# Hybrid layer: S5, cross-attention, SSD mixing and a gated feed-forward network

A Trainium2 kernel in Tile, and a series of changes to it. Each change is traced through the code, then its result is given.

The kernel computes most of its matrix products on TensorE as three passes over high and low float32r parts, which `split_into` makes from raw weight tiles (`wr`, three slots) into rings of six `wh` and six `wl` tiles. `wino_run` forms pairs of output blocks from seven products each and calls `tick()` after every product, so that side generators such as `s5_params` and `mem_work` advance between products. Short-lived tiles share the four `ev` slots of the `ep` pool, and the last pair of the first phase stays in `a1_last` until `finish()` has drained the side work. `s5_params` records its vector operations in `held_ops` and then issues them a few per step. Tile tracks data dependencies, and slot releases per tile, and the `InOrder` wrappers add an issue order on an engine where they are switched on.

## The inputs

The reference program's inputs, by name, type and shape:

~~~text
x: float32 [1, 1024, 1024]
mem: float32 [1, 256, 1024]
norm_mix: float32 [1, 1024]
w_in: float32 [1, 1024, 9760]
s5_lambda_re: float32 [1, 64, 64]
s5_lambda_im: float32 [1, 64, 64]
s5_log_dt: float32 [1, 64]
s5_b_re: float32 [1, 64, 64, 16]
s5_b_im: float32 [1, 64, 64, 16]
s5_c_re: float32 [1, 64, 16, 64]
s5_c_im: float32 [1, 64, 16, 64]
s5_d: float32 [1, 1024]
w_a_val: float32 [1, 1024, 1024]
w_a_gate: float32 [1, 1024, 1024]
m2_conv_w: float32 [1, 4, 3072]
m2_conv_b: float32 [1, 3072]
m2_dt_bias: float32 [1, 32]
m2_a_log: float32 [1, 32]
m2_d: float32 [1, 32]
m2_norm: float32 [1, 2048]
w_b: float32 [1, 2048, 1024]
norm_mem: float32 [1, 1024]
w_kv: float32 [1, 1024, 1024]
w_c: float32 [1, 512, 1024]
w_out: float32 [1, 1024, 1024]
norm_ffn: float32 [1, 1024]
w_up: float32 [1, 1024, 5632]
ffn_conv_w: float32 [1, 3, 5632]
ffn_conv_b: float32 [1, 5632]
w_down: float32 [1, 2816, 1024]
norm_final: float32 [1024]
~~~

## The kernel

This version passes the check below. Parts that the changes do not touch are left out, as marked.

~~~python
from collections import deque
from contextlib import ExitStack
import concourse.bass as bass
import concourse.tile as tile
from concourse import mybir
from concourse._compat import with_exitstack
F32 = mybir.dt.float32
F32R = mybir.dt.float32r
I32 = mybir.dt.int32
AF = mybir.ActivationFunctionType
ALU = mybir.AluOpType
AX = mybir.AxisListType
PSUM = bass.MemoryType.PSUM
DRAM = bass.MemoryType.DRAM
P = 128
T = 1024
D = 1024
HALF = 512
KD = D // P
MEM = 256
EPS = 1e-6
DFF = 2816
NFF = DFF // P
C_U, C_Z, C_X, C_DT, C_Q, C_G = 0, 1024, 3072, 6144, 6176, 6688
NCH = 8
GELU_C = 0.7978845608028654
LOG2E = 1.4426950408889634
MAGIC = 12582912.0
class InOrder:
    def __init__(self, tc, engine):
        self.tc, self.engine, self.on, self.prev = tc, engine, False, None
    def _put(self, r):
        if self.on and self.prev is not None:
            self.tc.add_manual_dep(r.ins, self.prev.name,
                                   mybir.DependencyInfo(mybir.DependencyClass.NoSync, mybir.DependencyReason.SCHED_ONLY),
                                   reason="order")
        self.prev = r.ins
    def __getattr__(self, name):
        f = getattr(self.engine, name)
        def put(*args, **kw):
            r = f(*args, **kw)
            self._put(r)
            return r
        return put
@with_exitstack
def hybrid_layer(ctx: ExitStack, tc: tile.TileContext, a: dict, out: bass.AP):
    nc = tc.nc
    V, S, G, TE, SY = (InOrder(tc, e) for e in (nc.vector, nc.scalar, nc.gpsimd, nc.tensor, nc.sync))
# ... lines 49 to 51 left out
    def pool(name, bufs=1, side="left", space=None):
        kw = {} if space is None else {"space": space}
        if space is None:
            kw["reuse_waits"] = "tile"
            kw["side"] = side
        return tc.tile_pool(name=name, bufs=bufs, **kw)
    rp = ctx.enter_context(pool("align", side="right"))
    def pad(pl, nbytes):
        nc.gpsimd.memset(pl.tile([P, nbytes // 4], F32, name="pad"), 0.0)
# ... lines 61 to 64 left out
    ctx.callback(lambda: banks.close())
    def set_banks(name, n_g, n_s, g_last=False):
        nonlocal banks, pg, ps, ps2
        banks.close()
        banks = ExitStack()
        def psum(nm, bufs):
            return banks.enter_context(pool(nm + name, bufs=bufs, space=PSUM))
        ps2 = None if n_g else [psum(f"p{n}", 4) for n in range(2)]
        pg = psum("pg", 2) if n_g and not g_last else None
        ps = psum("ps", n_s) if n_g else ps2[0]
        if g_last:
            pg = psum("pg", 2)
# ... lines 77 to 79 left out
    def dram(name, shape):
        return dp.tile(shape, F32, name=name)
    ident, tri, ones = (rp.tile([P, 136 if n == "ones" else P], F32, name=n) for n in ("ident", "tri", "ones"))
    ones = ones[:, 0:P]
    dtb, alog, drow = (rp.tile([P, 32], F32, name=n) for n in ("dtb", "alog", "drow"))
    dcol = rp.tile([P, 16], F32, name="dcol")
# ... lines 86 to 90 left out
    held_ops = {"on": False, "ops": []}
    def later(f, *args):
        if held_ops["on"]:
            held_ops["ops"].append(lambda: f(*args))
        return held_ops["on"]
    def vcopy(o, i):
        if not later(vcopy, o, i):
            V.tensor_copy(o, i)
    def tt(o, i0, i1, op, e=V):
        if later(tt, o, i0, i1, op, e):
            return
        e.tensor_tensor(out=o, in0=i0, in1=i1, op=op)
    def ts(o, i0, s1, op0, s2=None, op1=None, e=V):
        if later(ts, o, i0, s1, op0, s2, op1, e):
            return
        if s2 is None:
            e.tensor_scalar(out=o, in0=i0, scalar1=s1, scalar2=None, op0=op0)
        else:
            e.tensor_scalar(out=o, in0=i0, scalar1=s1, scalar2=s2, op0=op0, op1=op1)
    def stt(o, i0, s, i1, op0, op1):
        if later(stt, o, i0, s, i1, op0, op1):
            return
        V.scalar_tensor_tensor(out=o, in0=i0, scalar=s, in1=i1, op0=op0, op1=op1)
    def copy(o, i, scale=1.0):
        S.activation(out=o, in_=i, func=AF.Copy, scale=scale)
    def split_into(h, l, src, scale=None, e=V):
        copy(h, src, 1.0 if scale is None else scale)
        if scale is None:
            tt(l, src, h.bitcast(F32), ALU.subtract, e)
        else:
            stt(l, src, scale, h.bitcast(F32), ALU.mult, ALU.subtract)
    def bc(ap, n):
        return ap.unsqueeze(len(ap.shape)).to_broadcast(list(ap.shape) + [n])
    def rsqrt(dst, ss, n, scale, tp):
        v = tp.tile([P, n], F32, tag="rs_v", name="rs_v", bufs=2)
        w = tp.tile([P, n], F32, tag="rs_w", name="rs_w", bufs=2)
        yi = tp.tile([P, n], I32, tag="rs_i", name="rs_i", bufs=2)
        ts(v, ss, scale, ALU.mult, EPS, ALU.add)
        ts(yi, v.bitcast(I32), 1, ALU.logical_shift_right)
        ts(yi, yi, -1.0, ALU.mult, float(0x5F3759DF), ALU.add)
        y = yi.bitcast(F32)
        for it in range(3):
            tt(w, y, y, ALU.mult)
            stt(w, w, -0.5, v, ALU.mult, ALU.mult)
            o = dst if it == 2 else y
            stt(o, w, 1.5, y, ALU.add, ALU.mult)
    def exp_small(o, xin, scr):
        t, n, r, q, ni = scr
        ni = ni.bitcast(I32)
        ts(t, xin, -87.0, ALU.max, 88.0, ALU.min)
        ts(n, t, LOG2E, ALU.mult, MAGIC, ALU.add)
        ts(n, n, -MAGIC, ALU.add)
        stt(r, n, -0.693359375, t, ALU.mult, ALU.add)
        stt(r, n, 2.12194440e-4, r, ALU.mult, ALU.add)
        ts(q, r, 1.0 / 5040, ALU.mult)
        for c in (1.0 / 720, 1.0 / 120, 1.0 / 24, 1.0 / 6, 0.5, 1.0):
            stt(q, q, c, r, ALU.add, ALU.mult)
        ts(n, n, 8388608.0, ALU.mult, 127.0 * 8388608.0, ALU.add)
        vcopy(ni, n)
        stt(o, q, 1.0, ni.bitcast(F32), ALU.add, ALU.mult)
    RING, RAWS = 6, 3
    RATE_S5, RATE_ATT, RATE_SSD = 1.0, 2.2, 1.75
    SSD_LAG = (7, 1)
    S5_LAG = (2, 1.5, 2, 0.5, 2, 3.5)
    U_PLAIN, FF_PLAIN = 4, 3
    G_S5, G_ATT, G_SSD = range(0, 9), range(9, 12), range(12, 24)
    def win(c0, m=P):
        return ("p", "w_in", 0, KD, c0, m)
    u_pairs = [(("w_in", C_U + m * P), ("w_in", C_U + (m + 1) * P)) for m in range(U_PLAIN, 8, 2)]
    u_outs = [(("u", m), ("u", m + 1)) for m in range(U_PLAIN, 8, 2)]
    xz = [(("x", 16 + 2 * m), ("x", 17 + 2 * m)) for m in range(4)] + [(("x", m), ("z", m)) for m in range(16)]
# ... lines 162 to 173 left out
    jobs += [("p", "w_b", pr * 1024, KD, m * P, P) for pr in range(2) for m in range(8)]
    jobs += [("o", nq, kk) for nq in range(4) for kk in range(2)]
    for j in range(FF_PLAIN):
        jobs += [("p", "w_up", 0, KD, j * P, P), ("p", "w_up", 0, KD, (NFF + j) * P, P)]
    jobs += [("w", p) for p in ff_pairs]
    PRODS = {"P1": ("A11", "B11"), "P2": ("A12", "B21"), "P6": ("S2", "T2"), "P5": ("S1", "T1"),
             "P7": ("S3", "T3"), "P3": ("S4", "B22"), "P4": ("A22", "T4")}
    NK = NFF // 2
    A_AT = {n: i for i, n in enumerate(("A11", "S3", "A12", "A22", "S2", "S4", "S1"))}
    T_AT = {n: i for i, n in enumerate(("T1", "T2", "T3", "T4"))}
    dents = [(p, k) for p in PRODS for k in range(NK)]
    on_pool = set()
# ... lines 186 to 194 left out
    rawt, sums, ready = {}, {}, []
    pos = {"raw": 0, "freed": 0, "ent": 0, "use": 0}
    def w_raw():
        n, r = raw_list[pos["raw"]]
        pos["raw"] += 1
        jb = jobs[n]
        if jb[0] == "p":
            _, nm, r0, nk, c0, m = jb
            shape = [P, nk, m]
        elif jb[0] == "w":
            nm, c0 = jb[1][r]
            r0, nk, m, shape = 0, KD, P, [P, KD, P]
        else:
            nm, r0, nk, c0, m, shape = "w_out", jb[2] * HALF, 4, jb[1] * 256, 256, [P, 4, 256]
        t = wp.tile(shape, F32, tag="wr", name="wr", bufs=RAWS)
        SY.dma_start(out=t, in_=a[nm][0][r0:r0 + nk * P, c0:c0 + m].rearrange("(k p) c -> p k c", p=P))
        rawt[n, r] = t
    def raw(n, r):
        while (n, r) not in rawt:
            w_raw()
        return rawt[n, r]
    def w_ent():
        n, e = ents[pos["ent"]]
        pos["ent"] += 1
        jb = jobs[n]
        if jb[0] == "w":
            if e == "A12":
                r1, r2 = raw(n, 0), raw(n, 1)
                sm = {k: wns[0].tile([P, 4, P], F32, tag="wS", name="wS", bufs=5) for k in ("S1", "S2", "S3", "S4")}
                tt(sm["S1"], r2[:, 0:4, :], r2[:, 4:8, :], ALU.add, G)
                tt(sm["S2"], sm["S1"], r1[:, 0:4, :], ALU.subtract, G)
                tt(sm["S3"], r1[:, 0:4, :], r2[:, 0:4, :], ALU.subtract, G)
                tt(sm["S4"], r1[:, 4:8, :], sm["S2"], ALU.subtract, G)
                sums[n] = sm
            src = {"A11": lambda: raw(n, 0)[:, 0:4, :], "A12": lambda: raw(n, 0)[:, 4:8, :],
                   "A22": lambda: raw(n, 1)[:, 4:8, :]}.get(e, lambda: sums[n][e])()
            pos["freed"] += 2 * (e == "A22")
            if e == "S3":
                sums.pop(n)
        elif jb[0] == "p":
            src = raw(n, 0)[:, 4 * e:4 * e + 4, :]
            pos["freed"] += e == jb[3] // 4 - 1
        else:
            src = raw(n, 0)[:, 2 * e:2 * e + 2, :]
            pos["freed"] += e
        shape = list(src.shape)
        h = wp.tile(shape, F32R, tag="wh", name="wh", bufs=RING)
        l = wp.tile(shape, F32R, tag="wl", name="wl", bufs=RING)
        split_into(h, l, src, e=G if jobs[n] in on_pool else V)
        ready.append((n, e, h, l))
# ... lines 245 to 268 left out
    def finish():
        while side:
            step()
    def delay(n, fn):
        late.append([n, fn])
# ... lines 274 to 284 left out
    def flush():
        while late:
            late.pop(0)[1]()
    def mm3(o, pairs, first=True, last=True, again=False):
        n = len(pairs)
        for i, (ah, al, bh, bl) in enumerate(pairs):
            TE.matmul(o, ah, bh, start=first and i == 0, stop=False, skip_group_check=again)
            TE.matmul(o, ah, bl, start=False, stop=False, skip_group_check=again)
            TE.matmul(o, al, bh, start=False, stop=last and i == n - 1, skip_group_check=again)
    def gemm_fm(job, mv, by_rows=False):
# ... lines 295 to 297 left out
        o = pg.tile([P, T], F32, tag="g", name="g")
# ... lines 299 to 305 left out
    def gemm_first(js, mv):
        es = [[take(jb, e, live=2 * n + e) for e in range(2)] for n, jb in enumerate(js)]
        os_ = []
        for n in range(len(js)):
            os_.append(pg.tile([P, T], F32, tag="g", name="g") if n < 2 else
                       [ps.tile([P, HALF], F32, tag="s", name="g3") for hf in range(2)])
# ... lines 312 to 318 left out
    def gemm_halves(job, mv, epi):
        nk, m = job[3], job[5]
        es = [take(job, e, live=e) for e in range(nk // 4)]
        for hf in range(2):
            o = pg.tile([P, HALF], F32, tag="gh", name="gh")
# ... lines 324 to 328 left out
    def wino_run(pairs, ops, epi, last=None):
        def prod(o, job, e, op, first):
            h, l = take(job, e)
            bh, bl = ops[op]
            mm3(o, [(h[:, k, :], l[:, k, :], bh[:, k, :], bl[:, k, :]) for k in range(4)], first=first, again=not first)
            tick()
        def sc():
            return wns[0].tile([P, HALF], F32, tag="sc", name="sc", bufs=3)
# ... lines 337 to 339 left out
        for n, jb in enumerate(("w", p) for p in pairs):
            ps = ps2[n % 2]
            A, B, C, E = (ps2[(n + 1) % 2].tile([P, HALF], F32, tag="s", name="w" + k) for k in "ABCE")
            s1, s2 = sc(), sc()
            keep = last is not None and n == len(pairs) - 1
            ua, ub = ((ep if keep else wns[0]).tile([P, T], F32, tag="ev" if keep else "uu", name=u, bufs=4)
# ... lines 346 to 358 left out
            prod(A, jb, "S3", "T3", False)
            tt(ub[:, hi], ub[:, hi], A, ALU.add)
            tt(ub[:, lo], ub[:, lo], A, ALU.add)
            if keep:
                last.append((n, ua, ub))
            else:
                epi(n, ua, ub)
        TE.on = False
    def wino_prep(b0, b1, t12, t3, t4, tmp, spill=None):
        for k in range(4):
# ... lines 369 to 371 left out
            for o, (h, l), kk in ((b11, b0, k), (b12, b1, k), (b21, b0, 4 + k), (b22, b1, 4 + k)):
                tt(o, h[:, kk, :].bitcast(F32), l[:, kk, :].bitcast(F32), ALU.add, G if kk < 4 else V)
            if spill is not None:
                SY.dma_start(out=spill[k], in_=b12)
            tt(t1, b12, b11, ALU.subtract)
            tt(b12, b22, b12, ALU.subtract)
            tt(t2, b22, t1, ALU.subtract)
            tt(t4[k], b21, t2, ALU.subtract)
            split_into(t12[0][:, k, :], t12[1][:, k, :], t1)
            split_into(t12[0][:, 4 + k, :], t12[1][:, 4 + k, :], t2)
            split_into(t3[0][:, k, :], t3[1][:, k, :], b12)
            yield
    def wino_ops(b0, b1, t12, t3):
        def part(t, i):
            return tuple(x[:, 4 * i:4 * i + 4, :] for x in t)
        return {"B11": part(b0, 0), "B21": part(b0, 1), "T4": part(b1, 0), "B22": part(b1, 1),
                "T1": part(t12, 0), "T2": part(t12, 1), "T3": t3}
    def open_wn(es, side="left"):
        wns.append(es.enter_context(pool("wn", side=side)))
        es.callback(wns.clear)
    def stash4():
        t = [ep.tile([P, T], F32, tag="ev", name="t4", bufs=4) for _ in range(2)]
        return [t[k // 2][:, k % 2 * HALF:(k % 2 + 1) * HALF] for k in range(4)]
    def uu_tmp():
        return wns[0].tile([P, T], F32, tag="uu", name="uut", bufs=4)
    def gain_row(v, gp):
        t = gp if isinstance(gp, bass.AP) else gp.tile([P, D], F32, tag="gain", name="gain")
        SY.dma_start(out=t, in_=v.partition_broadcast(P))
        return t
    def norm_x(xt, gain, hp_, bufs):
        ss = cp.tile([P, 1], F32, tag="nss", name="nss", bufs=2)
        rs = cp.tile([P, 1], F32, tag="nrs", name="nrs", bufs=2)
        hx = hp_.tile([P, D], F32, tag="ev", name="hx", bufs=bufs)
# ... lines 405 to 411 left out
    def norm_T(hx, dh, dl):
        for kq in range(2):
            pt = ps.tile([P, 4, P], F32, tag="s", name="pt")
            for k in range(4):
                TE.transpose(pt[:, k, :], hx[:, (kq * 4 + k) * P:(kq * 4 + k + 1) * P], ident)
            split_into(dh[:, kq * 4:kq * 4 + 4, :], dl[:, kq * 4:kq * 4 + 4, :], pt)
    def hl_tile(pl, shape, bufs, tag="hl"):
        h = pl.tile(shape, F32R, tag=tag + "H", name=tag + "H", bufs=bufs)
        l = pl.tile(shape, F32R, tag=tag + "L", name=tag + "L", bufs=bufs)
        return h, l
    stage_a = ExitStack()
    hp = stage_a.enter_context(pool("hT", side="right"))
    hB = [hl_tile(hp, [P, KD, HALF], 2) for _ in range(2)]
    s5e = ExitStack()
    s5p = s5e.enter_context(pool("s5p"))
    a1 = ExitStack()
    open_wn(a1)
    htp = a1.enter_context(pool("hTw", side="right"))
    t12 = hl_tile(htp, [P, KD, HALF], 1, "t12")
    t3 = hl_tile(htp, [P, 4, HALF], 1, "t3")
    gmix = [(wns[0].tile([P, 4, P], F32, tag="wS", name="gmix", bufs=5).rearrange("p k t -> p (k t)"),
             slice(n * HALF, (n + 1) * HALF)) for n in range(2)]
    xts = [(ep if i < 4 else wns[0]).tile([P, D], F32, tag="ev" if i < 4 else "uu", name="xt", bufs=4) for i in range(8)]
    for t, s in gmix:
        S.dma_start(out=t[0:1, :], in_=a["norm_mix"][0][s].unsqueeze(0))
    for i in range(8):
        SY.dma_start(out=xts[i], in_=x[i * P:(i + 1) * P, :])
        if i > 2 and i < 3 + RAWS:
            w_raw()
    sqd = pg.tile([P, T], F32, tag="g", name="sqd")
    dgs = wns[0].tile([P, 4, P], F32, tag="sc", name="dgs", bufs=3)
    def x_sq(i, ss, c):
        S.activation(out=sqd, in_=xts[i], func=AF.Square, accum_out=ss[:, c:c + 1])
    def x_rs(n):
        return (cp.tile([P, n], F32, tag="nss" + t, name="nss" + t, bufs=2) for t in "01")
    def x_T(i):
        hf, ii = divmod(i, 4)
        o = slice(ii * P, ii * P + P)
        for kq in range(2):
            pt = ps.tile([P, 4, P], F32, tag="s", name="pt")
            for k in range(4):
                xk = xts[i][:, (kq * 4 + k) * P:(kq * 4 + k + 1) * P]
                if hf == 0:
                    TE.matmul(pt[:, k, :], xk, dgs[:, ii, :], start=True, stop=True)
                else:
                    TE.transpose(pt[:, k, :], xk, ident)
            split_into(hB[hf][0][:, kq * 4:kq * 4 + 4, o], hB[hf][1][:, kq * 4:kq * 4 + 4, o], pt)
    def x_gain(i):
        for t, s in gmix:
            tt(xts[i][:, s], xts[i][:, s], t, ALU.mult)
    for e in (V, S, G, TE):
        e.on = True
    for t, s in gmix:
        gp = ps.tile([P, HALF], F32, tag="s", name="gps")
        TE.matmul(gp, ones[0:1, :], t[0:1, :], start=True, stop=True)
        V.tensor_copy(t, gp)
    for b in range(2):
        ss, rs = x_rs(2)
        for i in range(2):
            x_sq(2 * b + i, ss, i)
        for i in range(2):
            if b == 0 or i == 0:
                x_gain(2 * b + i)
            if i == 0:
                rsqrt(rs, ss, 2, 1.0 / D, cp)
                for j in range(2):
                    ts(dgs[:, 2 * b + j, :], ident, rs[:, j:j + 1], ALU.mult)
    for i in range(4):
        x_T(i)
        if i == 0:
            x_gain(3)
# ... lines 483 to 485 left out
    for e in (V, S, G, TE):
        e.on = False
    ss, rs = x_rs(4)
    for i in range(4):
        x_sq(4 + i, ss, i)
    rsqrt(rs, ss, 4, 1.0 / D, cp)
    for i in range(4):
        for t, s in gmix:
            stt(xts[4 + i][:, s], xts[4 + i][:, s], rs[:, i:i + 1], t, ALU.mult, ALU.mult)
        x_T(4 + i)
    def mv_h(k, hf):
        return hB[hf][0][:, k, :], hB[hf][1][:, k, :]
    def columns(name, rows, scale=None):
        n = sum(r.shape[0] for r in rows)
        st = ep.tile([P, P], F32, tag="ev", name="colst", bufs=4)
# ... lines 501 to 504 left out
        pt = ps.tile([P, P], F32, tag="s", name="colps")
        TE.transpose(pt[:, 0:n], st[0:n, :], ident[0:n, 0:n])
        t = cp.tile([P, n], F32, name=name)
# ... lines 508 to 512 left out
    def chan(v):
        return v.rearrange("(m p) -> m p", p=P)
# ... lines 515 to 533 left out
    def cmul(o_r, o_i, ar_, ai_, br_, bi_, t1, t2, e=V):
        tt(t1, ar_, br_, ALU.mult, e)
        tt(t2, ai_, bi_, ALU.mult, e)
        tt(o_r, t1, t2, ALU.subtract, e)
        tt(t1, ar_, bi_, ALU.mult, e)
        tt(t2, ai_, br_, ALU.mult, e)
        tt(o_i, t1, t2, ALU.add, e)
    NP = 32
    keep = s5p.tile([P, 1 + 14, NP], F32, name="s5keep")
    r8, er, ei = keep[:, 0, :], keep[:, 1:8, :], keep[:, 8:15, :]
    pwr, pwi, pfr, pfi = (s5p.tile([P, NP, 8], F32, name="s5" + n) for n in ("pwr", "pwi", "pfr", "pfi"))
    dk = s5p.tile([32, NP], F32, name="s5dk")
    def s5_params():
        st0 = ep.tile([NP, 3 * P + 34], F32, tag="ev", name="s5stg", bufs=4)
# ... lines 548 to 556 left out
        pt = ps.tile([P, 4, 32], F32, tag="s", name="s5pt")
# ... lines 558 to 561 left out
        scr = ep.tile([P, 30, NP], F32, tag="ev", name="s5scr", bufs=4)
        it = iter(range(30))
        def small():
            return scr[:, next(it), :]
# ... lines 566 to 568 left out
        V.tensor_copy(dk, pt[0:32, 3, :])
        yield
        held_ops["on"] = True
        ex = [small() for _ in range(5)]
        dt, mag, t1, t2, t3, t4 = (small() for _ in range(6))
        exp_small(dt, ld, ex)
        tt(t1, lr, dt, ALU.mult)
        exp_small(mag, t1, ex)
        th, kq, r = small(), small(), small()
# ... lines 578 to 587 left out
        ts(t1, t1, -MAGIC, ALU.add)
        m4, am, ck, sk = (small() for _ in range(4))
        stt(m4, t1, -4.0, kq, ALU.mult, ALU.add)
        ts(am, m4, -1.0, ALU.mult)
        tt(am, am, m4, ALU.max)
        ts(ck, am, -1.0, ALU.mult, 1.0, ALU.add)
        ts(sk, am, -1.0, ALU.mult, 2.0, ALU.add)
        tt(sk, sk, m4, ALU.mult)
        r2, sn, cs = small(), small(), small()
# ... lines 597 to 604 left out
        ts(cs, cs, 1.0, ALU.add)
        ec, esn = small(), small()
        cmul(ec, esn, cs, sn, ck, sk, t1, t2)
        def recip(t):
            if not later(recip, t):
                V.reciprocal(out=t, in_=t)
        def unit(c_, s_):
            tt(t1, c_, c_, ALU.mult)
            tt(t2, s_, s_, ALU.mult)
            tt(t1, t1, t2, ALU.add)
            ts(t1, t1, -0.5, ALU.mult, 1.5, ALU.add)
            tt(c_, c_, t1, ALU.mult)
            tt(s_, s_, t1, ALU.mult)
        ar, ai, fr, fi = pwr[:, :, 0], pwi[:, :, 0], pfr[:, :, 7], pfi[:, :, 7]
        tt(ar, mag, ec, ALU.mult)
        tt(ai, mag, esn, ALU.mult)
        den, am1 = small(), small()
        tt(t1, lr, lr, ALU.mult)
        tt(t2, li, li, ALU.mult)
        tt(den, t1, t2, ALU.add)
        recip(den)
        ts(am1, ar, -1.0, ALU.add)
        tt(t1, am1, lr, ALU.mult)
        tt(t2, ai, li, ALU.mult)
        tt(t1, t1, t2, ALU.add)
        tt(fr, t1, den, ALU.mult)
        tt(t1, ai, lr, ALU.mult)
        tt(t2, am1, li, ALU.mult)
        tt(t1, t1, t2, ALU.subtract)
        tt(fi, t1, den, ALU.mult)
        big = [scr[:, i:i + 4, :].rearrange("p a j -> p (a j)") for i in (3, 17)]
        def powers(pr, pi, d0, s0, n, k):
            b1, b2 = (b[:, 0:NP * n].rearrange("p (j t) -> p j t", t=n) for b in big)
            cmul(pr[:, :, d0:d0 + n], pi[:, :, d0:d0 + n], pr[:, :, s0:s0 + n], pi[:, :, s0:s0 + n],
                 bc(pwr[:, :, k - 1], n), bc(pwi[:, :, k - 1], n), b1, b2)
        for k in (1, 2, 4):
            powers(pwr, pwi, k, 0, k, k)
        for d0, k in ((6, 1), (4, 2), (0, 4)):
            powers(pfr, pfi, d0, d0 + k, k, k)
        tt(r8, mag, mag, ALU.mult)
        tt(r8, r8, r8, ALU.mult)
        tt(r8, r8, r8, ALU.mult)
        unit(ec, esn)
        for _ in range(2):
            cmul(t3, t4, ec, esn, ec, esn, t1, t2)
            unit(t3, t4)
            vcopy(ec, t3)
            vcopy(esn, t4)
        cmul(er[:, 0, :], ei[:, 0, :], ec, esn, ec, esn, t1, t2)
        unit(er[:, 0, :], ei[:, 0, :])
        for k in range(1, 7):
            cmul(er[:, k, :], ei[:, k, :], er[:, k - 1, :], ei[:, k - 1, :],
                 er[:, k - 1, :], ei[:, k - 1, :], t1, t2)
            unit(er[:, k, :], ei[:, k, :])
        held_ops["on"] = False
        while held_ops["ops"]:
            for f in held_ops["ops"][:3]:
                f()
            del held_ops["ops"][:3]
            yield
    s5_end = []
    def s5_work():
        with ExitStack() as es:
            sp = es.enter_context(pool("s5"))
            Tz = sp.tile([P, 16, NCH, 16], F32, name="s5T")
            G.memset(Tz, 0.0)
            bd = sp.tile([P, 2, NCH, 2, 16], F32, name="s5bd")
            G.memset(bd, 0.0)
            Hr = sp.tile([P, 8, P], F32, name="s5Hr")
            Hi = sp.tile([P, 8, P], F32, name="s5Hi")
# ... lines 675 to 678 left out
            def wt():
                return sp.tile([P, 8, P], F32, tag="w", name="s5w", bufs=2)
            def fl(t, s0, n):
                return t.rearrange("p j s k -> p j (s k)")[:, :, s0 * 16:(s0 + n) * 16]
            def loads(q):
                jj = slice(8 * q, 8 * q + 8)
                bcraw = ep.tile([P, 512], F32, tag="ev", name="s5bc", bufs=4)
# ... lines 686 to 693 left out
                U = sp.tile([P, 16, P], F32, tag="U", name="s5U", bufs=2)
# ... lines 695 to 709 left out
            def b_maps(jj, braw):
                BAr = sp.tile([P, 8, 8, 16], F32, tag="BAr", name="s5BAr")
                BAi = sp.tile([P, 8, 8, 16], F32, tag="BAi", name="s5BAi")
# ... lines 713 to 718 left out
            def c_transpose(craw):
                cps = ps.tile([P, 2, 8, 16], F32, tag="s", name="s5cps")
# ... lines 721 to 724 left out
            def c_maps(jj, cps):
                CAr = sp.tile([P, 8, 9, 16], F32, tag="CAr", name="s5CAr")
                CAi = sp.tile([P, 8, 9, 16], F32, tag="CAi", name="s5CAi")
# ... lines 728 to 731 left out
            def b_transpose(BA):
                BT = []
                for src, nm in zip(BA, ("BTr", "BTi")):
                    dst = sp.tile([P, 8, P], F32, tag=nm, name="s5" + nm)
                    for hh in range(2):
                        bps = ps.tile([P, 4, P], F32, tag="s", name="s5bps")
# ... lines 738 to 742 left out
            def lag_maps(q, CA):
                ksq = kS[q % 2]
                ktw = wt()
                for hh in range(2):
                    kps = ps.tile([32, 4, P], F32, tag="s", name="s5kps")
# ... lines 748 to 752 left out
                    KT = ktw[0:32, 4 * hh:4 * hh + 4, :]
                    copy(KT, kps)
                    dg = sp.tile([32, 4, 16], F32, tag="dg", name="s5dg")
# ... lines 756 to 763 left out
            def phases(jj):
                Rr = sp.tile([P, 8, P], F32, tag="Rr", name="s5Rr")
                Ri = sp.tile([P, 8, P], F32, tag="Ri", name="s5Ri")
                G.memset(Rr[:, :, 0:1], 1.0)
                G.memset(Ri[:, :, 0:1], 0.0)
                return Rr, Ri
            def double(R, jj, ks):
                Rr, Ri = R
                for k in ks:
                    n = 1 << k
                    tmp = sp.tile([P, 8, 64], F32, tag="ph", name="s5ph")[:, :, 0:n]
# ... lines 775 to 782 left out
            def sums(hh, BT, U):
                s_ = []
                for nm, bt in zip(("s5sr", "s5si"), BT):
                    o = ps.tile([P, 4, P], F32, tag="s", name=nm)
# ... lines 787 to 793 left out
            def decay(jj):
                D0 = ep.tile([P, 8, P], F32, tag="ev", name="s5D0", bufs=4)
                copy(D0[:, :, 1:P], bc(r8[:, jj], P - 1))
                G.memset(D0[:, :, 0:1], 0.0)
                return D0
# ... lines 799 to 827 left out
            def outputs(hh, U, CA):
                yps = [ps.tile([P, 4, P], F32, tag="s", name="s5yp") for _ in range(2)]
# ... lines 830 to 841 left out
            def gelu(q, hh, yps):
                end = (q, hh) == (3, 1)
                Y = (ep if end else sp).tile([P, 4, 2, P], F32, tag="ev" if end else "Y", name="s5Y",
# ... lines 845 to 852 left out
            def y_store(q, hh, Y):
                gb = 16 * q + 8 * hh
                for t in range(8):
                    SY.dma_start(out=yv[:, gb:gb + 8, t, :],
                                 in_=Y[t * 16:(t + 1) * 16].rearrange("p j g c -> p (j g) c"))
# ... lines 858 to 860 left out
            for q in range(5):
# ... lines 862 to 865 left out
                if q < 4:
                    U, braw, craw = nl
                    BA = b_maps(jj, braw)
                    R = phases(jj)
# ... lines 870 to 878 left out
                if q < 4:
                    BT = b_transpose(BA)
                    double(R, jj, [6])
                    CA = c_maps(jj, cps)
# ... lines 883 to 899 left out
                W = [sp.tile([P, 8, P], F32, tag=t_, name="s5W") for t_ in ("BAr", "BAi")]
# ... lines 901 to 907 left out
    id16 = cp.tile([32, 16], F32, name="id16")
    tt(id16, ident[0:32, 0:16], ident[0:32, 16:32], ALU.add)
    def u_out(m, *os_):
        ut = ep.tile([P, NCH, P], F32, tag="ev", name="ut", bufs=4)
        n = P // len(os_)
        for i, o in enumerate(os_):
            copy(ut[:, :, i * n:(i + 1) * n], o.rearrange("p (c s) -> p s c", s=8))
        S.dma_start(out=uS[m * P:(m + 1) * P], in_=ut)
# ... lines 916 to 921 left out
    def x_out(m, o):
        v = ep.tile([P, T], F32, tag="ev", name="xv", bufs=4)
# ... lines 924 to 929 left out
    def z_out(m, o):
        z = ep.tile([P, T], F32, tag="ev", name="zs", bufs=4)
        S.activation(out=z, in_=o, func=AF.Silu)
        xc_store(24 + m, z)
# ... lines 934 to 945 left out
    def a1_epi(n, ua, ub):
        for (t, m), u in zip(a1_outs[n], (ua, ub)):
            out_fn[t](m, u)
    def mem_work():
        for t, nm in ((dtb, "m2_dt_bias"), (alog, "m2_a_log"), (drow, "m2_d")):
            SY.dma_start(out=t, in_=a[nm][0].partition_broadcast(P))
        yield 4
        for h2 in range(2):
            pp = slice(h2 * 64, (h2 + 1) * 64)
            V.tensor_copy(dcol[pp, :], drow[pp].rearrange("p (m h) -> p h m", h=2)[:, h2, :])
        hxs = []
        for i in range(2):
            xt = ep.tile([P, D], F32, tag="ev", name="mt", bufs=4)
            SY.dma_start(out=xt, in_=a["mem"][0][i * P:(i + 1) * P, :])
            hxs.append(norm_x(xt, None, ep, 4))
        yield 8
        for kq in range(2):
            mt = ep.tile([P, 4, MEM], F32, tag="ev", name="memT", bufs=4)
            for k2 in range(2):
                pt = ps.tile([P, 2, MEM], F32, tag="s", name="pt")
                for k in range(2):
                    kk = kq * 4 + k2 * 2 + k
                    for i in range(2):
                        TE.transpose(pt[:, k, i * P:(i + 1) * P], hxs[i][:, kk * P:(kk + 1) * P], ident)
                for k in range(2):
                    kk = kq * 4 + k2 * 2 + k
                    copy(mt[:, k2 * 2 + k, :], pt[:, k, :], colsC[:, 88 + kk:89 + kk])
            SY.dma_start(out=memS[:, kq * 4:kq * 4 + 4, :], in_=mt)
        yield
    def idle(n):
        yield n
    side.extend([idle(30), s5_params(), mem_work()])
    pace.update(rate=1.0, credit=0.0)
    set_banks("1", 0, 8)
    a1_last = []
    wino_run(a1_pairs, wino_ops(hB[0], hB[1], t12, t3), a1_epi, a1_last)
    finish()
    for k in range(4):
        b12 = wns[0].tile([P, HALF], F32, tag="wS", name="b12", bufs=5)
# ... lines 985 to 987 left out
    def gate_tile(m):
        t = ep.tile([P, T], F32, tag="ev", name="gt", bufs=4)
        gemm_halves(win(C_G + m * P), mv_h, lambda s, o: S.activation(out=t[:, s], in_=o, func=AF.Tanh, scale=0.5))
        SY.dma_start(out=gS[m // 8, m % 8], in_=t)
    set_banks("2", 1, 6, True)
# ... lines 993 to 998 left out
    for m in range(4):
        t = ep.tile([P, T], F32, tag="ev", name="qt", bufs=4)
# ... lines 1001 to 1009 left out
    def att_work(tp, es):
# ... lines 1011 to 1014 left out
        for k in range(0, KD, 4):
            r = ep.tile([P, 4, MEM], F32, tag="ev", name="mr", bufs=4)
            SY.dma_start(out=r, in_=memS[:, k:k + 4, :])
            split_into(mh[:, k:k + 4, :], ml[:, k:k + 4, :], r)
        def query(h):
            r = ep.tile([P, T], F32, tag="ev", name="qr", bufs=4)
            SY.dma_start(out=r, in_=qS[h])
            qT[h] = hl_tile(tp, [P, T], 2, "qT")
            split_into(*qT[h], r)
# ... lines 1024 to 1029 left out
        def v_tok(m, vT):
            vp = ps.tile([P, 2, P], F32, tag="s", name="vps")
            for kt in range(2):
                TE.transpose(vp[:, kt, :], vT[:, kt * P:(kt + 1) * P], ident)
            split_into(v[0][:, :, m, :], v[1][:, :, m, :], vp)
        for m in range(8):
            o = ps.tile([P, MEM], F32, tag="s", name="kvps")
# ... lines 1037 to 1041 left out
            else:
                vT = tp.tile([P, MEM], F32, tag="vT", name="vT", bufs=2)
# ... lines 1044 to 1053 left out
        def scores(h, u):
            sc = ps.tile([P, 2, MEM], F32, tag="s", name="sc")
            mx = t2.tile([P, 2], F32, tag="mx", name="mx", bufs=3)
            sm = t2.tile([P, 2], F32, tag="sm", name="sm", bufs=3)
            pr = t2.tile([P, 2, MEM], F32, tag="pr", name="pr", bufs=4)
# ... lines 1059 to 1072 left out
        def probs_T(pr, pT, i2):
            tp_ = ps.tile([P, 2, 2, P], F32, tag="s", name="ptps")
# ... lines 1075 to 1079 left out
        def values(h, hf, pT):
            o = ps.tile([P, HALF], F32, tag="s", name="pvps")
            mm3(o, [(v[0][:, kt, h, :], v[1][:, kt, h, :]) + tuple(t[:, kt].rearrange("p i t -> p (i t)") for t in pT)
                    for kt in range(2)])
            at = t2.tile([P, HALF], F32, tag="at", name="at", bufs=2)
# ... lines 1085 to 1103 left out
    sdt = ds0.tile(NC32, F32, name="sdt")
    atok = ds0.tile(NC32, F32, name="atok")
    sds = ds0.tile(NC32, F32, name="sds")
    sdec = ds0.tile(NC32, F32, name="sdec")
    def bch(ap):
        return ap.unsqueeze(1).to_broadcast([P, NCH, 32])
    def dt_work(dT, q_):
        na = q_.tile([P, 32], F32, name="na")
        ex = q_.tile([P, 5, 32], F32, name="ex")
        exp_small(na, alog, [ex[:, i, :] for i in range(5)])
        ts(na, na, -1.0, ALU.mult)
        dp_ = ps.tile(NC32, F32, tag="s", name="dtps")
        for c in range(NCH):
            TE.transpose(dp_[:, c, :], dT[:, c * P:(c + 1) * P], ident[0:32, 0:32])
        vv, e, z, z2, q = (q_.tile(NC32, F32, name=f"dt{i}") for i in range(5))
# ... lines 1119 to 1135 left out
        cu = ps.tile(NC32, F32, tag="s", name="cups")
        TE.matmul(cu, tri, dA, start=True, stop=True)
        V.tensor_copy(atok, cu)
        la = ps.tile(NC32, F32, tag="s", name="laps")
# ... lines 1140 to 1143 left out
        aTs = ep.tile([32, NCH, P], F32, tag="ev", name="aTs", bufs=4)
        for c4 in range(0, NCH, 4):
            aT = ps.tile([32, 4, P], F32, tag="s", name="aTps")
# ... lines 1147 to 1152 left out
    with ExitStack() as es:
# ... lines 1154 to 1157 left out
        dT = tp.tile([32, T], F32, name="dtT")
# ... lines 1159 to 1170 left out
    def ssd_work():
        steps = [(g, c) for g in range(4) for c in range(NCH)]
        def loads(g, c):
            xc = dsp.tile([P, 10, P], F32, tag="xc", name="xc", bufs=5)
            SY.dma_start(out=xc, in_=xcS[g, c])
            seg = dsp.tile([P, 8, P], F32, tag="seg", name="seg", bufs=5)
            SY.dma_start(out=seg, in_=aD[c, 8 * g:8 * g + 8, :].partition_broadcast(P))
            ea = dsp.tile([P, 4, P], F32, tag="ea", name="ea", bufs=5)
# ... lines 1179 to 1182 left out
        def prep(g, c, xc, seg):
# ... lines 1184 to 1186 left out
            xp = ps.tile([P, 8, 64], F32, tag="s", name="xp")
            for j in range(4):
                TE.transpose(xp[:, 2 * j:2 * j + 2, :].rearrange("p h d -> p (h d)"), xs[j], ident)
            bp = ps.tile([P, 2, P], F32, tag="s", name="bp")
# ... lines 1191 to 1193 left out
            xdt = dsp.tile([P, 8, 64], F32, tag="xdt", name="xdt", bufs=3)
            xdd = dsp.tile([P, 8, 64], F32, tag="xdd", name="xdd", bufs=3)
            Bt = dsp.tile([P, P], F32, tag="Bt", name="Bt", bufs=3)
            cbm = dsp.tile([P, P], F32, tag="cbm", name="cbm", bufs=2)
# ... lines 1198 to 1213 left out
        for n, (g, c) in enumerate(steps):
# ... lines 1215 to 1223 left out
            yd = ps.tile([P, 4, P], F32, tag="s", name="yd")
            if c > 0:
                yo = ps.tile([P, 4, P], F32, tag="s", name="yo")
# ... lines 1227 to 1232 left out
            if c < NCH - 1:
                st_ = ps.tile([P, 8, 64], F32, tag="s", name="st")
                TE.matmul(st_, Bt, xdd, start=True, stop=True)
                Hn = dsp.tile([P, 8, 64], F32, tag="Hs", name="Hs", bufs=2)
# ... lines 1237 to 1241 left out
            y = dsp.tile([P, 4, P], F32, tag="y", name="y", bufs=2)
            if c > 0:
                tt(y, yo, ea, ALU.mult)
                tt(y, y, yd, ALU.add)
            tt(y, y if c > 0 else yd, xc[:, 0:4, :], ALU.add)
            tt(y, y, xc[:, 6:10, :], ALU.mult)
            SY.dma_start(out=ySSD[g * 512:(g + 1) * 512, cs].rearrange("(j p) t -> p j t", p=P), in_=y)
            if c < NCH - 1:
                Hs = Hn
            yield
    def load_chunk(src, pl, bufs, scale=None, cols=None, perm=False):
        h, l = hl_tile(pl, [P, 4, T], bufs)
        for k in range(4):
            raw = ep.tile([P, T], F32, tag="ev", name="ck", bufs=4)
            SY.dma_start(out=raw, in_=src[k * P:(k + 1) * P])
            hv, lv, rv = h[:, k, :], l[:, k, :], raw[:, :]
            if perm:
                hv = hv.rearrange("p (c t) -> p c t", t=8)
                lv = lv.rearrange("p (c t) -> p c t", t=8)
                rv = rv.rearrange("p (t c) -> p c t", t=8)
            split_into(hv, lv, rv, scale if cols is None else cols[:, k:k + 1])
        return h, l
    ssd1 = ExitStack()
    dsp = ssd1.enter_context(pool("ssd"))
    side.append(ssd_work())
    pace["rate"] = RATE_SSD
    for m in G_SSD:
        if m == G_SSD[-1]:
            finish()
            ssd1.close()
            cps = ExitStack()
            cpl = cps.enter_context(pool("cp0"))
            ch = load_chunk(atS, cpl, 1)
        gate_tile(m)
    ssd.close()
    stage_a.close()
    set_banks("3", 2, 4)
    TE.on = SY.on = False
    h2s = ExitStack()
    h2p = h2s.enter_context(pool("h2", side="right"))
    mgs = ExitStack()
    mgp = mgs.enter_context(pool("mg", side="right"))
    wb = ExitStack()
    wbp = wb.enter_context(pool("wb"))
    mg = mgp.tile([P, KD, T], F32, tag="m32", name="mg")
    def mv_c(chunks):
        def f(k, hf):
            h, l = chunks[k // 4]
            return h[:, k % 4, hf * HALF:(hf + 1) * HALF], l[:, k % 4, hf * HALF:(hf + 1) * HALF]
        return f
    def gate_in(b, m):
        t = ep.tile([P, T], F32, tag="ev", name="gi", bufs=4)
        SY.dma_start(out=t, in_=gS[b, m])
        return t
    def y_norm():
        acc = wbp.tile([P, T], F32, name="acc")
        for i in range(16):
            yq = wbp.tile([P, T], F32, tag="yq", name="yq")
# ... lines 1300 to 1304 left out
        sst = ps.tile([P, 8], F32, tag="s", name="sst")
        for i in range(8):
            TE.matmul(sst[:, i:i + 1], acc[:, i * P:(i + 1) * P], ones[:, 0:1], start=True, stop=True)
        ivt = wbp.tile([P, 8], F32, name="ivt")
        rsqrt(ivt, sst, 8, 1.0 / 2048, cp)
        yield
        for hf in range(2):
            ib = ps.tile([P, 4, P], F32, tag="s", name="ib")
            for i in range(4):
                dgi = wbp.tile([P, P], F32, tag="dgi", name="dgi", bufs=2)
# ... lines 1315 to 1317 left out
    def down_sums():
        pieces = [(k, c) for k in range(NK) for c in range(2)]
        got = {}
        for n in range(len(pieces) + 2):
# ... lines 1322 to 1327 left out
            if n < len(pieces):
                k, c = pieces[n]
                rs = []
                for b in range(2):
                    r = wbp.tile([P, 2, 256], F32, tag=f"dr{b}", name=f"dr{b}", bufs=2)
# ... lines 1333 to 1336 left out
            if 1 <= n <= len(pieces):
                r0, r1 = got[n - 1]
                t = wbp.tile([P, 2, 256], F32, tag="dt", name="dt")
# ... lines 1340 to 1345 left out
    invb = wbp.tile([P, T], F32, name="invb")
# ... lines 1347 to 1355 left out
    for m in range(KD):
# ... lines 1357 to 1360 left out
        sg = ep.tile([P, T], F32, tag="ev", name="sg", bufs=4)
# ... lines 1362 to 1391 left out
    x1 = mgp.tile([P, 8, D], F32, tag="m32", name="x1")
    for i in range(8):
        SY.dma_start(out=x1[:, i, :], in_=x[i * P:(i + 1) * P, :])
    sq4 = wop.tile([P, 8, 4], F32, name="sq4")
    h2 = [None, None]
    for nq in range(4):
        ws = [take(("o", nq, kk), e, live=2 * kk + e) for kk in range(2) for e in range(2)]
        for i in range(8):
# ... lines 1400 to 1402 left out
            o = ps.tile([P, 256], F32, tag="s", name="wops")
# ... lines 1404 to 1412 left out
            if nq == 3 and i % 2:
# ... lines 1414 to 1416 left out
                for n in range(2):
                    hx = ep.tile([P, D], F32, tag="ev", name="hx", bufs=4)
# ... lines 1419 to 1424 left out
    def mv_2(k, hf):
        h, l = h2[hf]
        return h[:, k, :], l[:, k, :]
# ... lines 1428 to 1433 left out
    def ff_conv(m, o):
        v = ep.tile([P, T], F32, tag="ev", name="fv", bufs=4)
# ... lines 1436 to 1440 left out
    def ff_a(j, oa):
        va = ff_conv(j, oa)
        S.activation(out=va, in_=va, func=AF.Silu)
        return va
# ... lines 1445 to 1454 left out
    def ff_b(j, va, ob):
        vb = ff_conv(NFF + j, ob)
        kp, odd = divmod(j, 2)
        if odd:
            tt(va, va, vb, ALU.mult)
            if kp in held:
                ff_sums(kp, held.pop(kp), va, vb, fsp.tile([P, HALF], F32, tag="fs1", name="fs1", bufs=2))
            else:
                return va, vb
        elif kp < NK - 1:
            held[kp] = fsp.tile([P, T], F32, tag="fh", name="fh")
# ... lines 1466 to 1469 left out
    def ff_epi(n, ua, ub):
        return ff_b(FF_PLAIN + n, ff_a(FF_PLAIN + n, ua), ub)
# ... lines 1472 to 1502 left out
    def d_raw():
# ... lines 1504 to 1512 left out
        for tg, src in (("ra", aS[k, :, A_AT[an], :]), ("rw", ws)):
            t = drp.tile([P, HALF], F32, tag=tg, name=tg, bufs=DRAWS)
# ... lines 1515 to 1517 left out
    def d_prep():
        dpos["ent"] += 1
        r = []
        for raw_, pl, tg in zip(draw.popleft(), (dap, wp), "aw"):
            h = pl.tile([P, HALF], F32R, tag=tg + "h", name=tg + "h", bufs=RING)
            l = pl.tile([P, HALF], F32R, tag=tg + "l", name=tg + "l", bufs=RING)
# ... lines 1524 to 1535 left out
    DRAWS = 4
# ... lines 1537 to 1542 left out
    va = xfp.tile([P, T], F32, name="fh20")
    SY.dma_start(out=va.rearrange("p (h x) -> p h x", h=2), in_=aS[NK - 1, :, 0:2, :])
    vs = ff_epi(*ff_last[0])
    S.on = False
    x1 = [xfp.tile([P, D], F32, name=f"x1f{i}") for i in range(8)]
    gfin = xfp.tile([P, D], F32, name="gfin")
    sq2 = xfp.tile([P, 8, 2], F32, name="sq2")
    def half_done(i, s):
        sq = ep.tile([P, HALF], F32, tag="ev", name="sq", bufs=4)
        xc = x1[i][:, s]
        S.activation(out=sq, in_=xc, func=AF.Square, accum_out=sq2[:, i, s.start // HALF:s.start // HALF + 1])
        tt(xc, xc, gfin[:, s], ALU.mult, G)
    def final_norm(i, n):
        ss = cp.tile([P, n], F32, tag="nss", name="nss", bufs=2)
        rs = cp.tile([P, n], F32, tag="nrs", name="nrs", bufs=2)
        tt(ss, sq2[:, i:i + n, 0], sq2[:, i:i + n, 1], ALU.add)
        rsqrt(rs, ss, n, 1.0 / D, cp)
        for q in range(n):
            if q % 2:
                copy(x1[i + q], x1[i + q], rs[:, q:q + 1])
            else:
                ts(x1[i + q], x1[i + q], rs[:, q:q + 1], ALU.mult)
            SY.dma_start(out=out[(i + q) * P:(i + q + 1) * P, :], in_=x1[i + q])
    DST = {"P1": ((0, lo),), "P2": ((0, lo),), "P6": ((0, hi),), "P5": ((4, hi),),
           "P7": ((4, lo), (4, hi)), "P3": ((0, hi),), "P4": ((4, lo),)}
    acc4 = [None, None]
    TE.on = True
    for n, p in enumerate(PRODS):
        last = n == len(PRODS) - 1
        more = p in ("P6", "P7", "P3")
        if not more:
            acc4[n % 2] = [ps2[n % 2].tile([P, HALF], F32, tag="s", name=f"d{p}") for _ in range(4)]
        bank = acc4[n % 2]
        def part(i, k, r):
            ah, al, bh, bl = r
            mm3(bank[i], [(ah[:, i * P:(i + 1) * P], al[:, i * P:(i + 1) * P], bh, bl)],
                first=k == 0 and not more, last=k == NK - 1, again=more)
        def done(i):
            for i0, s in DST[p]:
                xc = x1[i0 + i][:, s]
                tt(xc, xc, bank[i], ALU.add)
        tail = 3 if last else 0
        for k in range(NK - tail):
# ... lines 1586 to 1591 left out
            if n == 0 and k == 5:
                ff_sums(NK - 1, va, *vs, xfp.tile([P, HALF], F32, name="fs20"))
# ... lines 1594 to 1611 left out
_INS = ["x", "mem", "norm_mix", "w_in", "s5_lambda_re", "s5_lambda_im", "s5_log_dt", "s5_b_re", "s5_b_im",
# ... lines 1613 to 1615 left out
def kernel(**inputs):
# ... lines 1617 to 1621 left out
    for name in _INS:
        v = _np.ascontiguousarray(inputs[name])
        arrays[f"in_{name}"] = v
        args[name] = nc.dram_tensor(f"in_{name}", v.shape, mybir.dt.from_np(v.dtype), kind="ExternalInput").ap()
    out = nc.dram_tensor("out", (1, T, D), F32, kind="ExternalOutput").ap()
# ... lines 1627 to 1631 left out
~~~

## The check

Each version is built for the chip and then run in the instruction-level simulator with its race detector on. The run must end, and the outputs must be finite and agree with the reference within bounds. A version can fail by a data race (a PSUM bank conflict among them), a semaphore race, a deadlock, NaN or inf, wrong values, a read of memory that it has not written, or a refusal by the build. The simulator fills memory that was never written with NaN and refuses most reads of bytes that still belong to an earlier tile. Tile gives a tile its slot at its first write; tiles of one tag take their slots in the order in which the code first writes them, while other ready work may be reordered; a deadlock over slots is found when the kernel is built.

## Change 1, to the kernel above

~~~diff
--- before.py
+++ after.py
@@ -182,7 +182,7 @@
     A_AT = {n: i for i, n in enumerate(("A11", "S3", "A12", "A22", "S2", "S4", "S1"))}
     T_AT = {n: i for i, n in enumerate(("T1", "T2", "T3", "T4"))}
     dents = [(p, k) for p in PRODS for k in range(NK)]
-    on_pool = set()
+    on_pool = {win(C_U), win(C_U + P)}
     raw_list, ents = [], []
     for n, jb in enumerate(jobs):
         if jb[0] == "w":
@@ -370,7 +370,7 @@
             b11, b12, b21, b22 = e1[:, 0:HALF], e1[:, HALF:T], e2[:, 0:HALF], e2[:, HALF:T]
             t1, t2 = e3[:, 0:HALF], e3[:, HALF:T]
             for o, (h, l), kk in ((b11, b0, k), (b12, b1, k), (b21, b0, 4 + k), (b22, b1, 4 + k)):
-                tt(o, h[:, kk, :].bitcast(F32), l[:, kk, :].bitcast(F32), ALU.add, G if kk < 4 else V)
+                tt(o, h[:, kk, :].bitcast(F32), l[:, kk, :].bitcast(F32), ALU.add)
             if spill is not None:
                 SY.dma_start(out=spill[k], in_=b12)
             tt(t1, b12, b11, ALU.subtract)
@@ -456,9 +456,6 @@
                 else:
                     TE.transpose(pt[:, k, :], xk, ident)
             split_into(hB[hf][0][:, kq * 4:kq * 4 + 4, o], hB[hf][1][:, kq * 4:kq * 4 + 4, o], pt)
-    def x_gain(i):
-        for t, s in gmix:
-            tt(xts[i][:, s], xts[i][:, s], t, ALU.mult)
     for e in (V, S, G, TE):
         e.on = True
     for t, s in gmix:
@@ -470,16 +467,14 @@
         for i in range(2):
             x_sq(2 * b + i, ss, i)
         for i in range(2):
-            if b == 0 or i == 0:
-                x_gain(2 * b + i)
+            for t, s in gmix:
+                tt(xts[2 * b + i][:, s], xts[2 * b + i][:, s], t, ALU.mult)
             if i == 0:
                 rsqrt(rs, ss, 2, 1.0 / D, cp)
                 for j in range(2):
                     ts(dgs[:, 2 * b + j, :], ident, rs[:, j:j + 1], ALU.mult)
     for i in range(4):
         x_T(i)
-        if i == 0:
-            x_gain(3)
         if i < 2:
             w_ent()
             w_ent()
@@ -658,9 +653,9 @@
             unit(er[:, k, :], ei[:, k, :])
         held_ops["on"] = False
         while held_ops["ops"]:
-            for f in held_ops["ops"][:3]:
+            for f in held_ops["ops"][:2]:
                 f()
-            del held_ops["ops"][:3]
+            del held_ops["ops"][:2]
             yield
     s5_end = []
     def s5_work():
@@ -974,7 +969,7 @@
         yield
     def idle(n):
         yield n
-    side.extend([idle(30), s5_params(), mem_work()])
+    side.extend([idle(9), mem_work(), s5_params()])
     pace.update(rate=1.0, credit=0.0)
     set_banks("1", 0, 8)
     a1_last = []
@@ -1249,11 +1244,14 @@
             if c < NCH - 1:
                 Hs = Hn
             yield
-    def load_chunk(src, pl, bufs, scale=None, cols=None, perm=False):
+    def load_raw(src, k):
+        raw = ep.tile([P, T], F32, tag="ev", name="ck", bufs=4)
+        SY.dma_start(out=raw, in_=src[k * P:(k + 1) * P])
+        return raw
+    def load_chunk(src, pl, bufs, scale=None, cols=None, perm=False, raws=()):
         h, l = hl_tile(pl, [P, 4, T], bufs)
         for k in range(4):
-            raw = ep.tile([P, T], F32, tag="ev", name="ck", bufs=4)
-            SY.dma_start(out=raw, in_=src[k * P:(k + 1) * P])
+            raw = raws[k] if k < len(raws) else load_raw(src, k)
             hv, lv, rv = h[:, k, :], l[:, k, :], raw[:, :]
             if perm:
                 hv = hv.rearrange("p (c t) -> p c t", t=8)
~~~

The change moves the weight splits of two jobs to Pool and the `wino_prep` sums to Vector, inlines `x_gain`, issues held operations two per step, runs `mem_work` before `s5_params`, and factors out `load_raw`. Two things are to be checked: whether the `ev` slots suffice for `mem_work`, `scr` and `a1_last` in the new order, and whether `xts[0]` to `xts[3]` are each multiplied by `gmix` once before `x_T`.

`idle(9)`, `yield 4` and `yield 8` put 21 steps before the last part of `mem_work`. At `rate=1.0` that is early: `u_pairs` and `xz` make 22 pairs for `wino_run`, each of seven products with a `tick()`, 154 in all, and only the last pair keeps `ua` and `ub`. `mem_work` holds two `hx` and one `mt`, three of the four `ev` slots. `scr` comes after it and is one tile. If its two-per-step list still runs in the last pair, `scr`, `ua` and `ub` fill three slots, and the fourth serves epilogue tiles such as `zs`, which their own stores free. No tile waits for one freed behind it.

With `b` and `i` each 0 and 1, `2 * b + i` names 0, 1, 2 and 3 once, and the two `gmix` slices cover all 1024 columns. Each `x_sq` precedes its tile's multiplication, so the tracked write-after-read leaves the square on raw `x`. All eight `tt` calls precede `x_T(0)`, the first of the `x_T` calls whose matmuls read the results. Every tile carries the gain once.

Verdict: it passes the check.

Result: the version passed the check.

## Change 2, to the kernel above

~~~diff
--- before.py
+++ after.py
@@ -639,17 +639,21 @@
                  bc(pwr[:, :, k - 1], n), bc(pwi[:, :, k - 1], n), b1, b2)
         for k in (1, 2, 4):
             powers(pwr, pwi, k, 0, k, k)
+            yield
         for d0, k in ((6, 1), (4, 2), (0, 4)):
             powers(pfr, pfi, d0, d0 + k, k, k)
+            yield
         tt(r8, mag, mag, ALU.mult)
         tt(r8, r8, r8, ALU.mult)
         tt(r8, r8, r8, ALU.mult)
+        yield
         unit(ec, esn)
         for _ in range(2):
             cmul(t3, t4, ec, esn, ec, esn, t1, t2)
             unit(t3, t4)
-            vcopy(ec, t3)
-            vcopy(esn, t4)
+            V.tensor_copy(ec, t3)
+            V.tensor_copy(esn, t4)
+        yield
         cmul(er[:, 0, :], ei[:, 0, :], ec, esn, ec, esn, t1, t2)
         unit(er[:, 0, :], ei[:, 0, :])
         for k in range(1, 7):
~~~

The change adds yields among the power and phase computations of `s5_params` and replaces two `vcopy` calls there with direct `V.tensor_copy` calls. Two things are to be checked: whether the copies into `ec` and `esn` are issued after the operations that write `t3` and `t4`, and whether no `tt`, `ts` or `stt` call of other code enters `held_ops` during the added yields.

`V.tensor_copy(ec, t3)` and `V.tensor_copy(esn, t4)` are issued at once, while `held_ops["on"]` is True and the `cmul` and `unit` that write `t3` and `t4` are only recorded. The copies stand ahead of their sources. That is a fault which only a run would meet, and the build comes first.

Eight yields now lie inside the window. Between them `wino_run` makes entries through `w_ent`: `copy(h, src)` is issued, but `tt(l, ...)` goes through `later` into the list. A `wh` slot is freed only after that `tt` has read `h`, and a `wr` slot only after its recorded readers have run. Six such entries fill `RING` = 6, so the next activation into `wh` stops, and the next load into `wr`, with three slots, stops as well.

Sixty-six printed operations precede the first such `tt` in the list, at least 22 steps at three per step. Entries made after the window write `wl` directly and so come first in that tag's order. They need new `wh` slots, those need the recorded `tt`, and it waits behind their `wl` writes: a deadlock.

Verdict: it deadlocks.

Result: the version deadlocked.

~~~text
DeadlockException: Deadlock detected!
Tile wr_1488 (needed by I-1489, InstDMACopy from kernel.py::41) is waiting for a slot of tag 'wr' (without tag= or offset=, a tile's tag is its name) of pool 'weights' (bufs=3); all of that tag's slots are held by wr_1321, wr_1323, wr_1486.
Tile wh_1585 (needed by I-1587, InstActivation from kernel.py::41) is waiting for a slot of tag 'wh' (without tag= or offset=, a tile's tag is its name) of pool 'weights' (bufs=6); all of that tag's slots are held by wh_1468, wh_1483, wh_1518, wh_1534, wh_1549, wh_1569.
If the tiles on a line above must be live at the same time, raise bufs= for their tag or give some of them another tag.
  line 1631, in kernel: with tile.TileContext(nc) as tc:
~~~

## Change 3, to the kernel above

~~~diff
--- before.py
+++ after.py
@@ -146,7 +146,7 @@
         for c in (1.0 / 720, 1.0 / 120, 1.0 / 24, 1.0 / 6, 0.5, 1.0):
             stt(q, q, c, r, ALU.add, ALU.mult)
         ts(n, n, 8388608.0, ALU.mult, 127.0 * 8388608.0, ALU.add)
-        vcopy(ni, n)
+        V.tensor_copy(ni, n)
         stt(o, q, 1.0, ni.bitcast(F32), ALU.add, ALU.mult)
     RING, RAWS = 6, 3
     RATE_S5, RATE_ATT, RATE_SSD = 1.0, 2.2, 1.75
@@ -182,7 +182,7 @@
     A_AT = {n: i for i, n in enumerate(("A11", "S3", "A12", "A22", "S2", "S4", "S1"))}
     T_AT = {n: i for i, n in enumerate(("T1", "T2", "T3", "T4"))}
     dents = [(p, k) for p in PRODS for k in range(NK)]
-    on_pool = set()
+    on_pool = {win(C_U), win(C_U + P)} | {win(C_Q + m * P) for m in range(4)} | {win(C_G + m * P) for m in G_S5}
     raw_list, ents = [], []
     for n, jb in enumerate(jobs):
         if jb[0] == "w":
@@ -432,10 +432,11 @@
     gmix = [(wns[0].tile([P, 4, P], F32, tag="wS", name="gmix", bufs=5).rearrange("p k t -> p (k t)"),
              slice(n * HALF, (n + 1) * HALF)) for n in range(2)]
     xts = [(ep if i < 4 else wns[0]).tile([P, D], F32, tag="ev" if i < 4 else "uu", name="xt", bufs=4) for i in range(8)]
-    for t, s in gmix:
-        S.dma_start(out=t[0:1, :], in_=a["norm_mix"][0][s].unsqueeze(0))
     for i in range(8):
         SY.dma_start(out=xts[i], in_=x[i * P:(i + 1) * P, :])
+        if i == 0:
+            for t, s in gmix:
+                gain_row(a["norm_mix"][0][s], t)
         if i > 2 and i < 3 + RAWS:
             w_raw()
     sqd = pg.tile([P, T], F32, tag="g", name="sqd")
~~~

The change makes the integer conversion in `exp_small` a direct `V.tensor_copy`, moves more weight splits to Pool, and loads `gmix` by a broadcast DMA. Two things are to be checked: whether the copy into `ni` is issued after the operations that write `n` in every caller of `exp_small`, and whether `gmix` holds the gain on all partitions after the remaining `ones` matmul and copy.

`s5_params` calls `exp_small` after `held_ops["on"] = True`. Each `ts` and `stt` then returns through `later` into the list, but `V.tensor_copy(ni, n)` does not ask `later`. It is issued on the spot, while none of the three `ts` calls that write `n` has been. `dt_work` calls it with the flag off again, so there the written order holds.

`n` is `ex[1]`, a slice of `scr`, which is an `ev` tile of 3840 bytes. The four slots served earlier tiles of the tag, among them `xv` of `x_out` with 4096 bytes. The copy has no earlier write of `n` to wait for and reads bytes that still belong to such a tile, which the simulator refuses. A chip would be harmed too: no recorded operation writes `ni`, so the last `stt` would use the stale value.

For `gmix`, `gain_row` fills all 128 partitions. The matmul of `ones[0:1, :]` with row 0 yields that same row on each partition, and `V.tensor_copy(t, gp)` puts it back, so this place holds. The version fails in `exp_small`.

Verdict: it reads memory that it has not written, or goes out of bounds.

Result: the version read memory that it had not written, or went out of bounds.

~~~text
RuntimeError: Attempt to read data for sbuf tensor s5scr_1447 (id: 239) accessed memory that's potentially conflicting with
  - xv_1192 (line 924, id: 195)
~~~

## Change 4, on top of change 1

~~~diff
--- before.py
+++ after.py
@@ -182,7 +182,7 @@
     A_AT = {n: i for i, n in enumerate(("A11", "S3", "A12", "A22", "S2", "S4", "S1"))}
     T_AT = {n: i for i, n in enumerate(("T1", "T2", "T3", "T4"))}
     dents = [(p, k) for p in PRODS for k in range(NK)]
-    on_pool = {win(C_U), win(C_U + P)}
+    on_pool = {win(C_U), win(C_U + P)} | {win(C_Q + m * P) for m in range(4)} | {win(C_G + m * P) for m in G_S5}
     raw_list, ents = [], []
     for n, jb in enumerate(jobs):
         if jb[0] == "w":
@@ -370,7 +370,7 @@
             b11, b12, b21, b22 = e1[:, 0:HALF], e1[:, HALF:T], e2[:, 0:HALF], e2[:, HALF:T]
             t1, t2 = e3[:, 0:HALF], e3[:, HALF:T]
             for o, (h, l), kk in ((b11, b0, k), (b12, b1, k), (b21, b0, 4 + k), (b22, b1, 4 + k)):
-                tt(o, h[:, kk, :].bitcast(F32), l[:, kk, :].bitcast(F32), ALU.add)
+                tt(o, h[:, kk, :].bitcast(F32), l[:, kk, :].bitcast(F32), ALU.add, G if kk < 4 else V)
             if spill is not None:
                 SY.dma_start(out=spill[k], in_=b12)
             tt(t1, b12, b11, ALU.subtract)
@@ -432,10 +432,11 @@
     gmix = [(wns[0].tile([P, 4, P], F32, tag="wS", name="gmix", bufs=5).rearrange("p k t -> p (k t)"),
              slice(n * HALF, (n + 1) * HALF)) for n in range(2)]
     xts = [(ep if i < 4 else wns[0]).tile([P, D], F32, tag="ev" if i < 4 else "uu", name="xt", bufs=4) for i in range(8)]
-    for t, s in gmix:
-        S.dma_start(out=t[0:1, :], in_=a["norm_mix"][0][s].unsqueeze(0))
     for i in range(8):
         SY.dma_start(out=xts[i], in_=x[i * P:(i + 1) * P, :])
+        if i == 0:
+            for t, s in gmix:
+                gain_row(a["norm_mix"][0][s], t)
         if i > 2 and i < 3 + RAWS:
             w_raw()
     sqd = pg.tile([P, T], F32, tag="g", name="sqd")
@@ -458,10 +459,6 @@
             split_into(hB[hf][0][:, kq * 4:kq * 4 + 4, o], hB[hf][1][:, kq * 4:kq * 4 + 4, o], pt)
     for e in (V, S, G, TE):
         e.on = True
-    for t, s in gmix:
-        gp = ps.tile([P, HALF], F32, tag="s", name="gps")
-        TE.matmul(gp, ones[0:1, :], t[0:1, :], start=True, stop=True)
-        V.tensor_copy(t, gp)
     for b in range(2):
         ss, rs = x_rs(2)
         for i in range(2):
@@ -1265,11 +1262,12 @@
     pace["rate"] = RATE_SSD
     for m in G_SSD:
         if m == G_SSD[-1]:
+            raws = [load_raw(atS, k) for k in range(2)]
             finish()
             ssd1.close()
             cps = ExitStack()
             cpl = cps.enter_context(pool("cp0"))
-            ch = load_chunk(atS, cpl, 1)
+            ch = load_chunk(atS, cpl, 1, raws=raws)
         gate_tile(m)
     ssd.close()
     stage_a.close()
@@ -1549,14 +1547,19 @@
         sq = ep.tile([P, HALF], F32, tag="ev", name="sq", bufs=4)
         xc = x1[i][:, s]
         S.activation(out=sq, in_=xc, func=AF.Square, accum_out=sq2[:, i, s.start // HALF:s.start // HALF + 1])
-        tt(xc, xc, gfin[:, s], ALU.mult, G)
+        if i < 4 or s is hi:
+            tt(xc, xc, gfin[:, s], ALU.mult, G)
     def final_norm(i, n):
         ss = cp.tile([P, n], F32, tag="nss", name="nss", bufs=2)
         rs = cp.tile([P, n], F32, tag="nrs", name="nrs", bufs=2)
         tt(ss, sq2[:, i:i + n, 0], sq2[:, i:i + n, 1], ALU.add)
         rsqrt(rs, ss, n, 1.0 / D, cp)
         for q in range(n):
-            if q % 2:
+            if i + q > 3:
+                xo = x1[i + q]
+                stt(xo[:, lo], xo[:, lo], rs[:, q:q + 1], gfin[:, lo], ALU.mult, ALU.mult)
+                copy(xo[:, hi], xo[:, hi], rs[:, q:q + 1])
+            elif q % 2:
                 copy(x1[i + q], x1[i + q], rs[:, q:q + 1])
             else:
                 ts(x1[i + q], x1[i + q], rs[:, q:q + 1], ALU.mult)
~~~

The change moves more weight splits and half of the `wino_prep` sums to Pool, broadcasts `gmix` by DMA alone, loads two `atS` pieces before `finish()`, and moves part of the final gain into `final_norm`. Two things are to be checked: whether the `raws` tiles can keep two `ev` slots through `finish()` without blocking other work, and whether each half of every `x1` tile is multiplied by `gfin` exactly once.

`load_raw` takes two `ev` tiles before `finish()`, which loops `while side` over what is left of `ssd_work`. The tiles in its printed lines, `xc`, `seg`, `ea`, `xdt`, `xdd`, `Bt`, `cbm`, `Hs` and `y`, come from `dsp`, and its PSUM tiles from `ps`. The `gt` of the preceding `gate_tile` is freed by its own store. After `ssd1.close()`, `load_chunk` reads `raws[0]` and `raws[1]` for `k` of 0 and 1 and calls `load_raw` for 2 and 3, four tiles for four slots. The splits that free `raws` write into `cpl`, which waits for `ssd_work`, and `ssd_work` reads no `raws` tile. The wait runs one way only.

In `half_done`, `i < 4 or s is hi` multiplies both halves of tiles 0 to 3 and only `hi` of tiles 4 to 7. In `final_norm`, `i + q > 3` selects tiles 4 to 7, where `stt` multiplies `lo` by `rs` and `gfin[:, lo]` and `copy` scales `hi` by `rs`. The squares are taken before either multiplication. Each of the sixteen halves meets `gfin` once.

Verdict: it passes the check.

Result: the version passed the check.
